# Transformer block: attention and mLSTM heads, then a gated feed-forward layer

A Trainium2 kernel in Tile, and a series of changes to it. Each change is traced through the code, then its result is given.

The kernel normalizes and modulates the rows, projects them, runs windowed attention and mLSTM heads, projects back through w_out, and ends with a gated feed-forward layer and a final norm. Large products split fp32 values into hi and lo parts, which `mm3` joins with three matmuls, and the feed-forward products follow a seven-product block scheme with operands A11 to A22. The feed-forward layer has 44 units, and the printed loop runs all but the last; while unit n multiplies, `beside` prepares the weights of unit n + 1 in a ring of 12 tiles, except that unit 22 reuses those of unit 21, and refills the activations at the turn from one half to the other. TensorE writes PSUM banks, ScalarE and VectorE evacuate and split, GpSimd adds, and SP loads and stores. Tile derives the waits from tile accesses, and pools on the left and right sides reuse the bytes of closed pools tile by tile.

## The inputs

The reference program's inputs, by name, type and shape:

~~~text
x: float32 [1, 2048, 1024]
c: float32 [1, 1024]
w_mod: float32 [1, 1024, 6144]
b_mod: float32 [1, 6144]
g_norm1: float32 [1, 1024]
w_in: float32 [1, 1024, 2832]
conv_w: float32 [1, 3, 1024]
conv_b: float32 [1, 1024]
b_gates: float32 [1, 16]
sink: float32 [1, 8]
g_attn_out: float32 [1, 512]
g_mlstm_out: float32 [1, 512]
w_out: float32 [1, 1024, 1024]
g_norm2: float32 [1, 1024]
w_ffn_in: float32 [1, 1024, 5632]
w_ffn_out: float32 [1, 2816, 1024]
g_final: float32 [1024]
~~~

## The kernel

This version passes the check below. Parts that the changes do not touch are left out, as marked.

~~~python
import math
from collections import deque
from contextlib import ExitStack
from itertools import chain, islice
import concourse.bass as bass
import concourse.tile as tile
from concourse import mybir
from concourse.masks import make_identity
from concourse._compat import with_exitstack
F32 = mybir.dt.float32
F32R = mybir.dt.float32r
BF16 = mybir.dt.bfloat16
I32 = mybir.dt.int32
AF = mybir.ActivationFunctionType
ALU = mybir.AluOpType
MUL, ADD, SUB, MAX, MIN = ALU.mult, ALU.add, ALU.subtract, ALU.max, ALU.min
PSUM = bass.MemoryType.PSUM
DRAM = bass.MemoryType.DRAM
P = 128
T = 2048
D = 1024
KT = D // P
NT = T // P
NB = T // 512
DFF = 2816
HA, KV, HD = 8, 2, 64
HM = 4
EPS = 1e-6
NEG = -1e30
C_QA, C_KA, C_VA, C_QM, C_KM, C_VM, C_OM, C_G = 0, 512, 640, 768, 1280, 1792, 2304, 2816
# ... lines 31 to 35 left out
):
# ... lines 37 to 41 left out
    cp = ctx.enter_context(tc.tile_pool(name="const", bufs=1))
    dp = ctx.enter_context(tc.tile_pool(name="dram", bufs=1, space=DRAM))
    pp = ctx.enter_context(tc.tile_pool(name="psum", bufs=2, space=PSUM))
    def bank(tag, name):
        return pp.tile([P, 512], F32, tag=tag, name=name, bufs={"g": 2, "a": 2, "b": 1, "c": 2, "d": 1}[tag])
    def mm3(o, lh, ll, rh, rl, first, last, skip=False):
        pe.matmul(o, lh, rh, start=first, stop=False, skip_group_check=skip)
        pe.matmul(o, lh, rl, start=False, stop=False, skip_group_check=skip)
        pe.matmul(o, ll, rh, start=False, stop=last, skip_group_check=skip)
    vst_d = dp.tile([T, KV, 2, HD], F32, name="vst_d")
    vaug_d = dp.tile([T, HM, 129], F32, name="vaug_d")
    qk_d = dp.tile([2, HM, NB, P, 512], F32, name="qk_d")
    qst_d = dp.tile([HA, P, T], F32, name="qst_d")
    kst_d = dp.tile([KV, 2, P, T], F32, name="kst_d")
    mxa_d = dp.tile([NT, 512, P], F32, name="mxa_d")
    mxm_d = dp.tile([HM, NT, P, P], F32, name="mxm_d")
    og_d = dp.tile([NT, HM, P, P], F32, name="og_d")
    x1_d = dp.tile([T, D], F32, name="x1_d")
    bc_d = dp.tile([HM, NT, 4, P], F32, name="bc_d")
    gate_d = dp.tile([2, D], F32, name="gate_d")
    hop_d = dp.tile([2, 7, 4, P, 512], F32, name="hop_d")
    wo_d = dp.tile([7, 4, P, 512], F32, name="wo_d")
    a_d = dp.tile([7, DFF // P // 2, P, 2, 512], F32, name="a_d")
    ident = cp.tile([P, P], F32, name="ident")
    make_identity(nc, ident)
    ones_r = cp.tile([P, P], F32R, name="ones_r")
    dve.memset(ones_r.bitcast(F32), 1.0)
    ones = ones_r.bitcast(F32)
    cols = cp.tile([P, 112], F32, name="cols")
    sc_col = cp.tile([P, KT], F32, name="sc_col")
    mod = cp.tile([P, 6, KT], F32, name="mod")
    gs1 = cp.tile([P, KT], F32, name="gs1")
    gs2 = cp.tile([P, KT], F32, name="gs2")
    cvw = cp.tile([P, 3, KT], F32, name="cvw")
    cvb = cp.tile([P, KT], F32, name="cvb")
    gml = cp.tile([P, HM], F32, name="gml")
    O_G1, O_BM, O_G2, O_CB, O_CW, O_GA, O_GM, N_A, N_B = 0, 8, 56, 64, 72, 96, 100, 56, 48
    def rsqrt(pl, v, n, d, tag, bufs=2):
        vv, hh, yi, a = (pl.tile([P, n], dt, tag=tag + i, name=tag + i, bufs=bufs)
# ... lines 81 to 94 left out
    def pull(n=1):
        while n > 0 and fill:
            if next(fill[0], None) is None:
                fill.popleft()
            else:
                n -= 1
    def finish_fill(g):
        while any(f is g for f in fill):
            pull()
    def split(src, hi, lo):
        act.activation(hi, src, AF.Copy)
        dve.tensor_tensor(lo, src, hi.bitcast(F32), SUB)
    xs, s2s = ExitStack(), ExitStack()
    hp = ctx.enter_context(tc.tile_pool(name="big", bufs=1, side="left"))
    def big(i, name, shape=(P, 2, 512), dt=F32R):
        return hp.tile(list(shape), dt, tag=f"big{i}", name=name)
    class Kt:
        def __init__(self, n, name):
            self.t = [[big(8 * n + 4 * z + i, name) for i in range(4)] for z in range(2)]
        def __call__(self, z, k, sl=slice(None)):
            return self.t[z][k // 2][:, k % 2, sl]
    hT = []
    def squares(pl, xt):
        ssq = pl.tile([P, 4], F32, tag="ssq", name="ssq")
        for i in range(4):
            jk = pl.tile([P, D], BF16, tag="junk", name="junk", bufs=1)
            act.activation(jk, xt[i], AF.Square, accum_out=ssq[:, i:i + 1])
        return ssq
    def scaled(xt, r, on_act=False):
        for i in range(4):
            if on_act:
                act.activation(xt[i], xt[i], AF.Copy, scale=r[:, i:i + 1])
            else:
                dve.tensor_scalar(xt[i], xt[i], r[:, i:i + 1], None, MUL)
    def turned(t, xt, k, tag, gs, shift):
        ps = bank(tag, "trn")
        for i in range(4):
            pe.transpose(ps[:, i * P:(i + 1) * P], xt[i][:, k * P:(k + 1) * P], ident)
        act.activation(t, ps, AF.Identity, bias=shift[:, k:k + 1], scale=gs[:, k:k + 1])
    def turned_split(pl, xt, k, gs, shift, dst):
        t = pl.tile([P, 512], F32, tag="ntmp", name="ntmp", bufs=2)
        turned(t, xt, k, "bd"[k % 2], gs, shift)
        dve.tensor_copy(dst(0, k), t)
        dve.tensor_tensor(dst(1, k), t, dst(0, k).bitcast(F32), SUB)
# ... lines 139 to 148 left out
    def mod_sum(pl, m, z, ws_, n_pe):
        acc = pl.tile([P, 512], F32, tag="macc", name="macc")
# ... lines 151 to 157 left out
        if n_pe:
# ... lines 159 to 162 left out
            row = pl.tile([1, 512], F32, tag="mrow", name="mrow", bufs=1)
# ... lines 164 to 174 left out
    def mod_bias(m, z, ps):
        o = O_BM + m * KT + 4 * z
        dve.tensor_tensor(mod[:, m, 4 * z:4 * z + 4], ps[:, :4], cols[:, o:o + 4], ADD)
    wslots = deque()
    def cols_steps(c0):
        pl, i = wslots[0]
        wslots.rotate(-1)
        r = pl.tile([P, D], F32, tag="wraw", name="wraw", bufs=1)
# ... lines 183 to 185 left out
        hi = pl.tile([P, D], F32R, tag=f"w{i}h", name="whi", bufs=1)
        lo = pl.tile([P, D], F32R, tag=f"w{i}l", name="wlo", bufs=1)
# ... lines 188 to 190 left out
    def proj_cols(c0):
        _, w = cols_steps(c0)
        return w
    maskb = cp.tile([P, 2, P], F32, name="maskb")
    s1 = xs.enter_context(tc.tile_pool(name="sx", bufs=2, side="left", reuse_waits="tile"))
    with tc.tile_pool(name="sw", bufs=2, side="right", reuse_waits="tile") as sw:
# ... lines 197 to 200 left out
        c8 = s1.tile([8, P], F32, name="c8", bufs=1)
        rows = [s1.tile([n, P], F32, name="rows", bufs=1) for n in (N_A, N_B)]
# ... lines 203 to 205 left out
        def load_x(n):
            r = []
            for i in range(4):
                t = (big(20 + 4 * n + i, "xt", (P, D), F32) if n in (1, 2) else
                     s1.tile([P, D], F32, tag="x4", name="xt", bufs=4))
# ... lines 211 to 217 left out
        cc8 = s1.tile([P, KT], F32, name="cc8", bufs=1)
        th = s1.tile([P, KT], F32, name="th", bufs=1)
# ... lines 220 to 223 left out
        def columns_of(z, o, n):
            ps = bank("ad"[z], "colps")
            pe.transpose(ps[:, :n], rows[z], ident[:n, :n])
            dve.tensor_copy(cols[:, o:o + n], ps[:, :n])
# ... lines 228 to 233 left out
        bg = sw.tile([P, 16], F32, name="bg", bufs=1)
        act.dma_start(bg, b_gates[0].partition_broadcast(P))
        NA, NV = 272, 384
        wh = sw.tile([P, KT, NA + NV], F32R, name="wnh", bufs=1)
        wl = sw.tile([P, KT, NA + NV], F32R, name="wnl", bufs=1)
        BD = (slice(0, 4), slice(4, 8))
        def scales(z):
            dve.scalar_tensor_tensor(gs1[:, BD[z]], mod[:, 1, BD[z]], 1.0, cols[:, O_G1 + 4 * z:O_G1 + 4 * z + 4], ADD, MUL)
# ... lines 242 to 249 left out
        def split_nat(z, r):
# ... lines 251 to 253 left out
            for i in range(4):
                k, v = 4 * z + i, r[1 + i // 2][:, i % 2]
                act.activation(wh[:, k, 144:], v, AF.Copy)
                (pool, dve)[i % 2].tensor_tensor(wl[:, k, 144:], v, wh[:, k, 144:].bitcast(F32), SUB)
        def norm1(n, xt):
            hT.append(Kt(n, f"hT{n}"))
            scaled(xt, rsqrt(s1, squares(s1, xt), 4, D, "rs"))
            yield True
            for k in range(KT):
                turned_split(s1, xt, k, gs1, mod[:, 0, :], hT[n])
                yield True
        wrow = deque(["big24", "big25", "big26", "big27"])
        def mod_row(m):
            for z in range(2):
                acc = sw.tile([P, 512], F32, tag="macc", name="macc", bufs=1)
                if m in (2, 5):
                    br = (s1 if m == 2 else wp).tile([1, 512], F32, tag="mrow" if m == 2 else "oth", name="brow", bufs=1)
                    sp.dma_start(br, b_mod[:, m * D + z * 512:m * D + (z + 1) * 512])
                for k in range(0, KT, 2):
                    w = (hp if "b" in wrow[0] else sw if "m" in wrow[0] else wp).tile([P, 2, 512], F32, tag=wrow[0], name="wmod", bufs=1)
# ... lines 274 to 281 left out
                hi = sw.tile([P, 512], F32R, tag="macch", name="macch", bufs=1)
                lo = sw.tile([P, 512], F32R, tag="maccl", name="maccl", bufs=1)
# ... lines 284 to 292 left out
                row = sw.tile([P, 512], F32, tag="macch", name="mrow", bufs=1)
# ... lines 294 to 301 left out
        def nat_mm(n, i, pa, pv, ks):
            for o, cs in ((pa[:, :NA], slice(0, NA)), (pv[:, :NV], slice(NA, NA + NV))):
                for k in ks:
                    lh, ll = (hT[n](s, k, slice(i * P, (i + 1) * P)) for s in (0, 1))
                    mm3(o, lh, ll, wh[:, k, cs], wl[:, k, cs], k == 0, k == KT - 1)
                    yield True
# ... lines 308 to 343 left out
        gn = cp.tile([P, 2, 2, HM, NT], F32, name="gn")
        bgv = bg.rearrange("p (d y h) -> p y d h", d=2, y=2)
        vecs = iter(())
        EVERY = ((0, 0, 0, 2), (8, 8, 8, 8), (2, 0, 0, 0), (0, 0, 0, 0))
        for n in range(NB):
# ... lines 349 to 361 left out
            for i in range(4):
# ... lines 363 to 371 left out
                if tt == 8:
# ... lines 373 to 375 left out
                    wp = ctx.enter_context(tc.tile_pool(name="w", bufs=1, side="left", reuse_waits="tile"))
                    wslots.extend([(wp, 0), (wp, 1)])
                    vecs = chain.from_iterable(mod_row(m) for m in range(3, 6))
                vs = sw.tile([P, KV, 2, HD], F32R, tag="vs", name="vs", bufs=1)
                va = sw.tile([P, HM, 129], F32, tag="va", name="va")
# ... lines 381 to 393 left out
    s2 = s2s.enter_context(tc.tile_pool(name="s2", bufs=2, side="right", reuse_waits="tile"))
    rT, wT, eT, dec = (s2.tile([P, P], F32, name=n, bufs=1) for n in ("rT", "wT", "eT", "dec"))
    def proj_mm(ps, w, n):
        for k in range(KT):
            for i in range(3):
                pe.matmul(ps, w[i == 2][:, k, :], hT[n](i == 1, k), start=(k == 0 and i == 0),
                          stop=(k == KT - 1 and i == 2))
                yield True
    def conv_tile(j, h, ws_=None):
# ... lines 403 to 405 left out
        edge = s2.tile([P, 2 * NB], F32, tag="edge", name="edge")
        prev = None
        def finish(a, n):
            t = s2.tile([P, 512], F32, tag="ctanh", name="ctanh")
            act.activation(t, a, AF.Tanh)
            dve.scalar_tensor_tensor(a, t, 1.0, a, ADD, MUL)
            yield True
            sp.dma_start(qk_d[j, h, n], a)
        end = None
        for n in range(NB):
# ... lines 416 to 420 left out
            a = s2.tile([P, 512], F32, tag="cacc", name="cacc", bufs=4)
# ... lines 422 to 435 left out
    def qk_att(pl, tags, j):
        w = proj_cols(C_QA + j * P)
        wait = deque()
        for n in range(NB):
            ps = bank("g", "gps")
# ... lines 441 to 447 left out
            hi = pl.tile([P, 512], F32R, tag=tags[0][0], name="qhi", bufs=tags[0][1])
            lo = pl.tile([P, 512], F32R, tag=tags[1][0], name="qlo", bufs=tags[1][1])
# ... lines 450 to 464 left out
    def o_tiles(heads, blocks, ws_):
        if not ws_:
            ws_.extend(proj_cols(C_OM + h * P) for h in heads)
        for n in blocks:
            for h, w in zip(heads, ws_):
# ... lines 470 to 473 left out
                t = pl.tile([P, 512], F32, tag=tag, name="oth", bufs=1)
# ... lines 475 to 477 left out
    def tick():
        due = [f for k, f in later if k <= 0]
        later[:] = [[k - 1, f] for k, f in later if k > 0]
        for f in due:
            f()
    def load_v(h, n):
        va = s2.tile([P, 4, 129], F32, tag="mv", name="mv", bufs=2)
        sp.dma_start(va, vaug_d[n * 512:(n + 1) * 512, h, :].rearrange("(c p) d -> p c d", p=P))
        return va
    def load_qk(h, j, n):
        t = s2.tile([P, 512], F32, tag="mqk", name="mqk", bufs=4)
        sp.dma_start(t, qk_d[j, h, n])
        return t
    def load_last(h):
        return load_qk(h, 1, NB - 1), load_v(h, NB - 1)
    def mlstm(h, nb, nf, last):
        DS = float(128 ** -0.5)
        row = lambda d, cc: d * 64 + h * NT + cc
        cb = s2.tile([P, NT, 129], F32, tag="cb", name="cb", bufs=1)
        eTv = eT.rearrange("p (d r) -> p d r", d=2)
        def load_bc(cc):
            bc = s2.tile([P, 4, P], F32, tag="bc", name="bc", bufs=3)
            sp.dma_start(bc.rearrange("p j t -> p (j t)"), bc_d[h, cc].rearrange("j t -> (j t)").partition_broadcast(P))
            return bc
        kns = {}
        def k_chunk(k_c, va_c, d, cc):
            kn = kns.get(cc)
            if kn is None:
                tp = bank("a", "ktp")
                pe.transpose(tp[:, :P], k_c, ident)
                kn = kns[cc] = s2.tile([P, P], F32, tag=f"kn{cc}", name="kn", bufs=1)
                act.activation(kn, tp[:, :P], AF.Copy)
            vw = s2.tile([P, 129], F32, tag="vw", name="vw", bufs=3)
# ... lines 511 to 513 left out
        def kv_mm(kn, vw, tag="a"):
            kvp = bank(tag, "kvp")
            pe.matmul(kvp[:, :129], kn, vw, start=True, stop=True)
            return kvp
# ... lines 518 to 544 left out
        def scores(cc):
# ... lines 546 to 553 left out
            ng = s2.tile([P, 2, P], F32, tag="ng", name="ng")
# ... lines 555 to 558 left out
            qs = s2.tile([P, 2, P], F32, tag="qs", name="qs")
# ... lines 560 to 562 left out
            sc = s2.tile([P, 2, P], F32, tag="sc", name="sc")
# ... lines 564 to 566 left out
        def products(cc, sc, qs, va_c, kv, cf):
            n, i = divmod(cc, 4)
            cn = None
            if kv:
                kvp = kv_mm(*kv)
                cn = s2.tile([P, 129], F32, tag="cf", name="cf")
# ... lines 573 to 585 left out
            if i == 0:
                out_[n] = (s2.tile([P, 4, P], F32, tag="hst", name="hst"), s2.tile([P, 4], F32, tag="mssq", name="mssq"))
            hst, ssq = out_[n]
            rd = s2.tile([P, 2], F32, tag="rd", name="rd")
# ... lines 590 to 594 left out
            jk = s2.tile([P, P], BF16, tag="mjk", name="mjk", bufs=1)
# ... lines 596 to 601 left out
        def store(n, hst):
            tp = bank("a", "htp")
            for i in range(4):
                pe.transpose(tp[:, i * P:(i + 1) * P], hst[:, i, :], ident)
            og = s2.tile([P, 512], F32, tag="og", name="og", bufs=1)
            act.activation(og, tp, AF.Copy, scale=gml[:, h:h + 1])
            sp.dma_start(mxm_d[h, 4 * n:4 * n + 4].rearrange("c p t -> p c t"), og.rearrange("p (c t) -> p c t", c=4))
# ... lines 609 to 617 left out
    def att_loads(bi, kv):
# ... lines 619 to 621 left out
        q = s3.tile([P, 4, P], F32R, tag="aq", name="aq")
        sp.dma_start(q.bitcast(F32), qst_d[kv * 4:kv * 4 + 4, :, bi * P:(bi + 1) * P].rearrange("h p t -> p h t"))
        kk = s3.tile([P, 2, 3 * P], F32R, tag="ak", name="ak")
        sp.dma_start(kk[:, :, :nk * P].bitcast(F32), kst_d[kv, :, :, ks].rearrange("z p t -> p z t"))
        v = s3.tile([P, 3, P], F32R, tag="av", name="av", bufs=4)
        sp.dma_start(v[:, :nk, :].bitcast(F32), vst_d[ks, kv].rearrange("(n p) z d -> p n (z d)", p=P))
        return bi, kv, nk, (k0 - bi + 1) * P, q, kk, v
    class Unit:
        def __init__(self, bi, kv, nk, j0, q, kk, v):
            self.bi, self.kv, self.nk, self.j0, self.q, self.kk, self.v = bi, kv, nk, j0, q, kk, v
            self.NK = nk * P
            self.nmx = s3.tile([P, 4], F32, tag="nmx", name="nmx")
            self.rs = s3.tile([P, 4], F32, tag="ars", name="ars")
            self.p, self.pt = [], []
        def score(self, g):
# ... lines 637 to 640 left out
            p = s3.tile([P, 3 * P], F32, tag="ap", name="ap", bufs=8)
# ... lines 642 to 646 left out
        def normalize(self):
            dn = s3.tile([P, 4], F32, tag="adn", name="adn")
# ... lines 649 to 654 left out
        def transpose(self, i):
# ... lines 656 to 660 left out
            hi = s3.tile([P, 512], F32R, tag="apth", name="apth", bufs=3)
            lo = s3.tile([P, 512], F32R, tag="aptl", name="aptl", bufs=3)
            split(tp, hi, lo)
            self.pt.append((hi, lo))
        def values(self, i):
# ... lines 666 to 672 left out
            if i == self.nk - 1:
                t = s3.tile([64, 512], F32, tag="at", name="at")
# ... lines 675 to 678 left out
    gbig = s2.tile([P, NT, 129], F32, tag="cb", name="gates", bufs=1)
    free = iter(range(NT))
    def gt(name, w=1):
        t = gbig[:, next(free), :P]
        return t if w == 1 else t[:, :w]
    def gates():
# ... lines 685 to 702 left out
        rw = s2.tile([1, 3, P], F32, name="rw", bufs=1)
# ... lines 704 to 720 left out
        sr = s2.tile([1, 2, P], F32, name="sr", bufs=1)
        act.activation(sr.rearrange("o j r -> o (j r)"), ps[:1, :2 * P], AF.Copy)
        mn = s2.tile([1, P], F32, name="mn", bufs=1)
# ... lines 724 to 763 left out
    def w_out_load(c_, k):
        r = [s2.tile([P, 2, 256], F32, tag="mqk", name=t, bufs=4) for t in ("bx", "by")]
        for t, k_ in zip(r, (k, k + 4)):
            sp.dma_start(t, w_out[k_ * P:(k_ + 1) * P].rearrange("p (m c) -> p m c", m=2)[:, :, c_ * 256:(c_ + 1) * 256])
        return r
    def w_out_gate(c_):
        gb = (wp.tile([P, 2, 256], F32, tag="oth", name="gb", bufs=1) if c_ else
              s2.tile([P, 2, 256], F32, tag="og", name="gb", bufs=1))
        for m in range(2):
            sp.dma_start(gb[:, m, :], gate_d[0, m * 512 + c_ * 256:m * 512 + (c_ + 1) * 256].partition_broadcast(P))
        return gb
    def w_out_ops():
# ... lines 776 to 780 left out
        for n, (c_, k) in enumerate(at_):
# ... lines 782 to 794 left out
            ta = s2.tile([P, 2, 256], F32, tag="bc", name="ts", bufs=3)
            tb = s2.tile([P, 2, 256], F32, tag="hst", name="ts")
# ... lines 797 to 849 left out
    s3 = s3s.enter_context(tc.tile_pool(name="s3", bufs=2, side="right", reuse_waits="tile"))
    bias = s3.tile([P, HA, 3 * P], BF16, name="abias", bufs=1)
    skb = s3.tile([P, HA], F32, name="skb", bufs=1)
    nsk = s3.tile([P, HA], F32, name="nsk", bufs=1)
    sp.dma_start(skb, sink[0].partition_broadcast(P))
    dve.tensor_scalar(nsk, skb, -1.0, None, MUL)
    dd = s3.tile([P, 3 * P], F32, tag="ap", name="dd", bufs=8)
    d2 = s3.tile([P, 3 * P], F32, tag="ap", name="d2", bufs=8)
# ... lines 858 to 866 left out
    BO = tuple(range(NB))
    TO = [4 * n + i for n in BO for i in range(4)]
# ... lines 869 to 873 left out
    def start_wo(u):
        hl = [[big(4 * u + 2 * z + i, "wo") for i in range(2)] for z in range(2)]
        wo.append(hl)
        for i in range(2):
            sp.dma_start(hl[1][i].bitcast(F32), wo_d[u, 2 * i:2 * i + 2].rearrange("k p t -> p k t"))
    def finish_wo(u):
        for hi, lo in zip(*wo[u]):
            act.activation(hi, lo.bitcast(F32), AF.Copy)
            dve.tensor_tensor(lo, lo.bitcast(F32), hi.bitcast(F32), SUB)
    class Pair:
        def __init__(self, p):
            self.tt = TO[2 * p]
            self.pl = mx if p else w0
            self.ops = []
        def load_a(self):
            self.a = self.pl.tile([P, 2, 4, P], F32, tag="ma", name="ma")
            sp.dma_start(self.a.rearrange("p i k t -> p (i k) t"),
                         mxa_d.rearrange("n (k p) t -> (n k) p t", p=P)[4 * self.tt:4 * self.tt + 8].rearrange("a p t -> p a t"))
        def load_m(self):
            self.m = self.pl.tile([P, 2, 4, P], F32, tag="mm", name="mm")
            for i in range(2):
                sp.dma_start(self.m[:, i], mxm_d[:, self.tt + i].rearrange("h p t -> p h t"))
        def load_gate(self):
            self.og = wp.tile([P, 2, 4, P], F32, tag="wraw", name="og", bufs=1)
            sp.dma_start(self.og.rearrange("p i k t -> p (i k) t"), og_d[self.tt:self.tt + 2].rearrange("i h p t -> p (i h) t"))
        def square(self, i, sq):
            act.activation(sq, self.a[:, i], AF.Square)
            pool.tensor_tensor(sq[:, 0:2], sq[:, 0:2], sq[:, 2:4], ADD)
            pool.tensor_tensor(sq[:, 0], sq[:, 0], sq[:, 1], ADD)
        def diagonal(self, r, dg):
            self.dg = dg
            for i in range(2):
                dve.tensor_scalar(dg[:, i], ident, r[:, i:i + 1], None, MUL)
        def scale(self):
            rb = bank("c", "arb")[:, :256].rearrange("p (i t) -> p i t", i=2)
            for i in range(2):
# ... lines 910 to 914 left out
        def gate(self):
            dve.scalar_tensor_tensor(self.m, self.og, 1.0, self.m, ADD, MUL)
        def sums(self, s2_):
            self.s2 = s2_
            pool.tensor_tensor(self.a21, self.a11, self.a21, SUB)
            pool.tensor_tensor(s2_, self.a22, self.a21, SUB)
        def s1(self):
            pool.tensor_tensor(self.a11, self.s2, self.a11, ADD)
        def s4(self):
            pool.tensor_tensor(self.a12, self.a12, self.s2, SUB)
        def hi(self):
            u = len(self.ops)
            self.f = (self.a11, self.a12, self.s2, self.a11, self.a21, self.a12, self.a22)[u]
            self.ops.append(mring_tile(("mA11", "mA12", "mS2", "mS1", "mS3", "mS4", "mA22")[u]))
            act.activation(self.ops[u][:, 0, :], self.f, AF.Copy)
        def lo(self):
            t = self.ops[-1]
            dve.tensor_tensor(t[:, 1, :], self.f, t[:, 0, :].bitcast(F32), SUB)
        def both(self):
            self.hi()
            self.lo()
    def columns(ps, i, sq):
        pe.matmul(ps[:, i:i + 1], sq[:, 0], ones[:, 0:1], start=True, stop=True)
    w0s = ExitStack()
    w0 = w0s.enter_context(tc.tile_pool(name="w0", bufs=1, side="left", reuse_waits="tile"))
    def first_pair(cur):
        cur.load_a()
        cur.load_m()
        cur.t = t = w0.tile([P, 4, P], F32, name="ms0")
# ... lines 944 to 994 left out
    mx = mxs.enter_context(tc.tile_pool(name="mx", bufs=2, side="right", reuse_waits="tile"))
# ... lines 996 to 998 left out
    def mring_tile(name):
        pl, tag = mring[0]
        mring.rotate(-1)
        return pl.tile([P, 2, 512], F32R, tag=tag, name=name, bufs=1)
    def load_xr(tt):
        xr = mx.tile([P, D], F32, tag="xr", name="xr", bufs=5)
        sp.dma_start(xr, x[tt * P:(tt + 1) * P, :])
        return xr
    def ms2():
        return mx.tile([P, 512], F32, tag="ms2", name="ms2", bufs=1)
    def diag():
        return mx.tile([P, 2, P], F32, tag="dg", name="dg")
# ... lines 1011 to 1029 left out
    w1 = w0s.enter_context(tc.tile_pool(name="w1", bufs=2, side="left", reuse_waits="tile"))
# ... lines 1031 to 1040 left out
    sq = w1.tile([P, 2, 4, P], F32, tag="msq", name="msq", bufs=1)
# ... lines 1042 to 1075 left out
    OPS = ("B11", "B21", "T2", "T1", "T3", "B22", "T4")
    class Rows:
        def __init__(self, p, xr):
            self.xr, self.z, self.cs = xr, p // 2, slice(p % 2 * 256, p % 2 * 256 + 256)
            self.ssq = xd.tile([P, 2], F32, tag="ssq", name="ssq")
            self.t, self.n = [], 0
        def square(self, i):
            jk = xd.tile([P, D], BF16, tag="junk", name="junk", bufs=1)
            act.activation(jk, self.xr[i], AF.Square, accum_out=self.ssq[:, i:i + 1])
        def scale(self, r):
            for i in range(2):
                act.activation(self.xr[i], self.xr[i], AF.Copy, scale=r[:, i:i + 1])
        def new(self):
            return xd.tile([P, 512], F32, tag="n2", name="n2", bufs=9)
        def ops(self, u, k):
            return hop_d[0, OPS.index(u), k:k + 2, :, self.cs].rearrange("k p t -> p k t")
        def put(self, u, k, t):
            sp.dma_start(self.ops(u, k), t.rearrange("p (k t) -> p k t", k=2))
        def turn(self, k):
            t = self.new()
            ps = bank("bd"[self.n % 2], "trn")
# ... lines 1097 to 1103 left out
        def step(self, i):
# ... lines 1105 to 1118 left out
            if i in (16, 21):
                self.b12 = self.turn(g)
            if i in (18, 23):
                self.b22 = self.turn(g + 4)
            if i in (20, 25):
                g = 2 * (i > 20)
                b11, b12, b22 = self.t[g], self.b12, self.b22
                t3 = wp.tile([P, 512], F32, tag="oth", name="n3", bufs=1) if g else self.new()
# ... lines 1127 to 1140 left out
    def norm2(hh, z, tags, lead):
        n = BO[2 * hh + z]
        xt = [xp.tile([P, D], F32, tag="xt", name="x1t", bufs=4) for _ in range(4)]
        for i in range(4):
            sp.dma_start(xt[i], x1_d[(4 * n + i) * P:(4 * n + i + 1) * P, :])
        op = {o: hop_d[hh, i] for i, o in enumerate(OPS)}
        new = lambda: xp.tile([P, 512], F32, tag="n2", name="n2", bufs=5)
        for _ in range(lead):
            yield True
        ssq = xp.tile([P, 4], F32, tag="ssq", name="ssq")
        for i in range(4):
            jk = xp.tile([P, D], BF16, tag="junk", name="junk", bufs=1)
            act.activation(jk, xt[i], AF.Square, accum_out=ssq[:, i:i + 1])
            yield True
        r = rsqrt(xp, ssq, 4, D, "rs")
        yield True
        yield True
        for i in range(4):
            act.activation(xt[i], xt[i], AF.Copy, scale=r[:, i:i + 1])
            yield True
        if z == 0:
            for k in range(KT):
                t = new()
                turned(t, xt, k, tags[k % 2], gs2, mod[:, 3, :])
                yield True
                sp.dma_start(op["B11" if k < 4 else "B21"][k % 4], t)
        else:
            for k in range(4):
                b11, b21, b12, b22, t3 = (new() for _ in range(5))
                sp.dma_start(b11, op["B11"][k])
                sp.dma_start(b21, op["B21"][k])
                turned(b12, xt, k, tags[0], gs2, mod[:, 3, :])
                yield True
                turned(b22, xt, k + 4, tags[1], gs2, mod[:, 3, :])
                yield True
                dve.tensor_tensor(t3, b22, b12, SUB)
                dve.tensor_tensor(b12, b12, b11, SUB)
                dve.tensor_tensor(b11, b22, b12, SUB)
                yield True
                dve.tensor_tensor(b21, b21, b11, SUB)
                for o, t in (("B22", b22), ("T3", t3), ("T1", b12), ("T2", b11)):
                    sp.dma_start(op[o][k], t)
                yield True
                sp.dma_start(op["T4"][k], b21)
    def refill_ops(hh):
        hls = []
        def start(u):
            hls.append([[big(4 * u + 2 * z + i, OPS[u]) for i in range(2)] for z in range(2)])
            for i in range(2):
                sp.dma_start(hls[u][1][i].bitcast(F32), hop_d[hh, u, 2 * i:2 * i + 2].rearrange("k p t -> p k t"))
        def finish(u):
            for hi, lo in zip(*hls[u]):
                act.activation(hi, lo.bitcast(F32), AF.Copy)
                dve.tensor_tensor(lo, lo.bitcast(F32), hi.bitcast(F32), SUB)
        return hls, finish, start
    ring = deque([("big", f"big{i}") for i in range(28, 32)] + [("w", f"w{i}{z}") for i in (1, 0) for z in "hl"]
                 + [("ff", f"r{i}") for i in range(4)])
    pools = {"w": wp, "big": hp}
    def ring_tile(name, shape=(P, 2, 512)):
        pl, tag = ring[0]
        ring.rotate(-1)
        return pools[pl].tile(list(shape), F32R, tag=tag, name=name, bufs=1)
    def load_raw(j, early=False):
        v = lambda t: t.rearrange("p (k c) -> p k c", c=P)
        g = wp.tile([P, D], F32, tag="wraw", name="graw", bufs=1)
        a21 = wp.tile([P, 512], F32, tag="oth", name="A21", bufs=1)
        a22 = (xd.tile([P, 512], F32, tag="n2", name="A22r", bufs=9) if early else
               pools["ff"].tile([P, 512], F32, tag="tm", name="A22r", bufs=2))
        cg, cu = (slice(o + j * P, o + (j + 1) * P) for o in (0, DFF))
        sp.dma_start(v(g), w_ffn_in[:, cg].rearrange("(k p) c -> p k c", p=P))
        sp.dma_start(v(a21), w_ffn_in[0:512, cu].rearrange("(k p) c -> p k c", p=P))
        sp.dma_start(v(a22), w_ffn_in[512:1024, cu].rearrange("(k p) c -> p k c", p=P))
        return g, a21, a22
    def weights(raw, early=False):
        g, a21, a22 = raw
        a11, a12 = g[:, :512], g[:, 512:]
        ws_ = {}
        def part(n, f):
            t = ws_[n] = ring_tile(n)
            act.activation(t[:, 0, :], f, AF.Copy)
            dve.tensor_tensor(t[:, 1, :], f, t[:, 0, :].bitcast(F32), SUB)
        f1, f2 = (xd.tile([P, 512], F32, tag="n2", name="sf", bufs=9) if early else
                  pools["ff"].tile([P, 512], F32, tag="sf", name="sf", bufs=2) for _ in range(2))
        pool.tensor_tensor(f1, a21, a22, ADD)
        pool.tensor_tensor(f2, f1, a11, SUB)
        part("A11", a11)
        yield True
        part("A12", a12)
        pool.tensor_tensor(a21, a11, a21, SUB)
        yield True
        pool.tensor_tensor(a12, a12, f2, SUB)
        part("S2", f2)
        yield True
        part("S1", f1)
        yield True
        part("S3", a21)
        yield True
        part("S4", a12)
        yield True
        part("A22", a22)
        yield [ws_[n] for n in ("A11", "A12", "S2", "S1", "S3", "S4", "A22")]
    NPR, KH, raws, put_off = NT // 2, DFF // P // 2, [], []
    xds = ExitStack()
    HI, LO = (5, 12, 17, 19, 21, 23, 25), (5, 13, 18, 20, 22, 24, 26)
    FIRST = (1, 2, 5, 8, 16, 20, 24)
    rows = None
    for p in range(NPR):
# ... lines 1248 to 1250 left out
        if p == NPR - 1:
            hop, finish_op, refill = refill_ops(0)
            def after(u):
                if u == 6:
                    raws.append(load_raw(KH, True))
                refill(u)
                if u > 2:
                    finish_op(u - 3)
            first_w = weights(first_raw, True)
        fill.append(out_proj(cur, xr0, after))
        for i in range(28):
# ... lines 1262 to 1276 left out
            if p == 0:
# ... lines 1278 to 1285 left out
                if i == 14:
                    w0s.close()
                    xd = xds.enter_context(tc.tile_pool(name="xd", bufs=2, side="left", reuse_waits="tile"))
            if nx2:
                if i == 2:
                    sq = [(xd.tile([P, 512], F32, tag="n2", name="msq", bufs=9) if p else
                           w1.tile([P, 512], F32, tag="sq", name="msq")).rearrange("p (k t) -> p k t", k=4) for _ in range(2)]
# ... lines 1293 to 1334 left out
    xp = ctx.enter_context(tc.tile_pool(name="xp", bufs=2, side="left", reuse_waits="tile"))
    with tc.tile_pool(name="ff", bufs=1, side="right", reuse_waits="tile") as ff:
        NJ = DFF // P
        def ot(name, shape=(P, 512), dt=F32):
            return ff.tile(list(shape), dt, tag="ot", name=name, bufs=6)
        AOP = {o: i for i, o in enumerate(("A11", "A12", "S4", "A22", "S1", "S2", "S3"))}
        kept = {}
        late = []
        def stores():
            for d, t in late:
                sp.dma_start(d, t)
            late.clear()
        def pair(hh, j, ws_, hop, after=lambda u: None, then=lambda u: None):
            def prod(u, ps, first=False):
                w, (hi, lo) = ws_[u], hop[u]
                for k in range(4):
                    ks = slice(k * P, (k + 1) * P)
                    mm3(ps, w[:, 0, ks], w[:, 1, ks], hi[k // 2][:, k % 2, :], lo[k // 2][:, k % 2, :],
                        first and k == 0, k == 3, True)
                after(u)
            def store(o, t):
                late.append((a_d[AOP[o], j % KH, :, hh, :], t))
            half = j // KH
            stores()
            s1_, g0, t0, u2, c5, u3 = (ot(n) for n in ("s1", "g0", "t0", "u2", "c5", "u3"))
            ps1, ps2, ps5 = bank("g", "fp"), bank("c", "fp"), bank("a", "fp")
            prod(0, ps1, True)
            act.activation(s1_, ps1, AF.Copy)
            then(0)
            prod(1, ps2, True)
            dve.tensor_tensor(g0, ps2, s1_, ADD)
            act.activation(t0, g0, AF.Tanh, scale=0.5)
            dve.scalar_tensor_tensor(g0, t0, 1.0, g0, ADD, MUL)
# ... lines 1368 to 1370 left out
            then(2)
# ... lines 1372 to 1379 left out
            dve.tensor_tensor(u2, ps5, u2, ADD)
            act.activation(t0, u2, AF.Tanh, scale=0.5)
            dve.scalar_tensor_tensor(u2, t0, 1.0, u2, ADD, MUL)
            then(5)
            prod(6, ps1)
            a0, a1 = u3, c5
            if not kept:
                a0, a1 = (ff.tile([P, 512], F32, tag=f"ka{i}", name=f"ka{i}", bufs=1) for i in range(2))
            pool.tensor_tensor(a1, c5, u2, MUL)
            dve.tensor_tensor(a0, ps1, g0, MUL)
            store(("A11", "A12")[half], a0)
            if half:
                store("A22", a1)
            if half == 0:
                pool.tensor_tensor(u2, a0, a1, SUB)
                store("S3", u2)
            then(6)
            if not kept:
                kept[half] = a0, a1
                return
            kept[half] = a0, a1
            (a11, a21), (a12, a22) = kept[0], kept[1]
            s1_, s2_, s4_ = (a21, a11, u2) if half else (a21, g0, a12)
            pool.tensor_tensor(s1_, a21, a22, ADD)
            store("S1", s1_)
            pool.tensor_tensor(s2_, s1_, a11, SUB)
# ... lines 1406 to 1408 left out
            kept.clear()
        pools["ff"] = ff
        pools["xp"] = xp
        norms = deque([norm2(1, 0, "bd", 4), norm2(1, 1, "bd", 1)])
        JO = [m * KH + j for j in range(KH) for m in range(2)]
        units = [(0, j) for j in JO] + [(1, j) for j in reversed(JO)]
        wseq = deque(JO[2:] + JO[-2::-1])
        raw, = raws
        for n, (hh, j) in enumerate(units[:-1]):
            ws_, turn = nxt_w, n == NJ - 1
            start = lambda u: None
            if turn:
                hop1, finish_op, start = refill_ops(1)
                assert not norms
            else:
                more_w = weights(raw)
            STEPS = (0, 0, 0, 2, 2, 1, 2) if n == 0 else (0, 0, 1, 1, 2, 2, 1)
            def beside(u):
                nonlocal nxt_w, raw
                if n == 0 and u < 3:
                    finish_op(u + 4)
                if n == NJ and u < 2:
                    finish_op(u + 5)
                if turn:
                    if u > 1:
                        finish_op(u - 2)
                    return
                for _ in range(STEPS[u]):
                    nxt_w = next(more_w)
                if u == 6 and wseq:
                    raw = load_raw(wseq.popleft())
                if n > 1 and u in (1, 3, 5) and norms and next(norms[0], None) is None:
                    norms.popleft()
            pair(hh, j, ws_, hop, start, beside)
            if turn:
                hop = hop1
        aring = deque([("ff", f"r{i}") for i in range(4)] + [("w", f"w{i}{z}") for i in (1, 0) for z in "hl"])
        wring = deque([("xp", "xt")] * 4)
        def from_ring(rg, name, shape):
            pl, tag = rg[0]
            rg.rotate(-1)
            return pools[pl].tile(list(shape), F32R, tag=tag, name=name, bufs=4 if tag == "xt" else 1)
        def raw_a(u, k):
            ah, al = (from_ring(aring, n, (P, D)) for n in ("ah", "al"))
            sp.dma_start(al.bitcast(F32), a_d[AOP[u], KH - 1 - k].rearrange("p h t -> p (h t)"))
            return ah, al
        def split_a(ah, al):
            act.activation(ah, al.bitcast(F32), AF.Copy)
            dve.tensor_tensor(al, al.bitcast(F32), ah.bitcast(F32), SUB)
            return ah, al
        def load_a(u, k):
            return split_a(*raw_a(u, k))
        def split_w(f):
            w = from_ring(wring, "w2", (P, 2, 512))
            act.activation(w[:, 0, :], f, AF.Copy)
            dve.tensor_tensor(w[:, 1, :], f, w[:, 0, :].bitcast(F32), SUB)
            return w
        W2 = [{}, {}, {}]
        W11, W12, W22 = range(3)
        def load_w2(b, k):
            if b < 2:
                if k < 2:
                    t = xp.tile([P, 512], F32, tag="n2", name="w2n", bufs=5)
                else:
                    if b == 0:
                        W2[2][k, "x"] = big(k, "w2x", dt=F32)
                    t = W2[2][k, "x"][:, b, :]
            elif k == NJ // 2 - 1:
                t = wp.tile([P, 512], F32, tag="oth", name="w2o", bufs=1)
# ... lines 1478 to 1485 left out
        def load_w21(k):
            sp.dma_start(W2[1][k], w_ffn_out[(NJ - 1 - k) * P:(NJ - k) * P, 0:512])
# ... lines 1488 to 1508 left out
        def operands(u, k):
            if u == "A11":
                load_w2(W11, k)
            if u == "S2":
                load_w2(W22, k)
            a = load_a(u, k)
            w = op_w(u, k)
            if u == "A11" :
                load_w2(W12, k)
            return a, w
        g2h = wp.tile([P, D], F32, tag="wraw", name="g2h", bufs=1)
# ... lines 1520 to 1536 left out
        deps = xp.tile([P, 1], F32, name="deps", bufs=1)
        dve.memset(deps, D * EPS)
        gfb = [ff.tile([P, 512], F32, tag="sf", name="gfb", bufs=2) for _ in range(2)]
        for m in range(2):
            sp.dma_start(gfb[m], g_final[m * 512:(m + 1) * 512].partition_broadcast(P))
        M = (slice(0, 512), slice(512, 1024))
        ra, rb = [], []
        def x1_row(tt, slot):
            t = big(slot, "x1r", (P, D), F32)
            sp.dma_start(t, x1_d[tt * P:(tt + 1) * P, :])
            return t
        def root(v0, v1):
            vv, hh, yi, a = (xp.tile([P, 1], dt, tag="fr" + i, name="fr" + i, bufs=2)
# ... lines 1550 to 1558 left out
        def square(z, m, o):
            jk = xp.tile([P, D], BF16, tag="junk", name="junk", bufs=1)
            act.activation(jk[:, M[m]], z[:, M[m]], AF.Square, accum_out=o)
        def row1(i):
            tt = TO[8 * (i // 4) + 4 + i % 4]
            xr = x1_row(tt, i % 2)
            z = rb[i]
            dve.tensor_tensor(z, z, xr, ADD)
            ssq = xp.tile([P, 2], F32, tag="fssq", name="fssq")
            jk = xp.tile([P, D], BF16, tag="junk", name="junk", bufs=1)
# ... lines 1569 to 1573 left out
        sq0 = [xp.tile([P, 2], F32, tag="fssq0", name="fssq0", bufs=8) for _ in range(8)]
        def row0(i):
            xr = x1_row(TO[8 * (i // 4) + i % 4], i % 2)
            dve.tensor_tensor(ra[i], ra[i], xr, ADD)
        def row0_half(i, m, ps):
            z = ra[i][:, M[m]]
            dve.tensor_tensor(z, z, ps, ADD)
            square(ra[i], m, sq0[i][:, m:m + 1])
        def evac(u, i, ps):
            if u == "A11":
                ra.append(big(16 + i, "ra", (P, D), F32))
            if u == "S3":
                rb.append(big(24 + i, "rb", (P, D), F32))
            a, b = (t[i] if i < len(t) else None for t in (ra, rb))
            if u in ("A11", "S2", "S3", "A22"):
                z, m = {"A11": (a, 0), "S2": (a, 1), "S3": (b, 1), "A22": (b, 0)}[u]
                dve.tensor_tensor(z[:, M[m]], ps, g2h[:, M[m]], MUL)
            elif u == "S1":
# ... lines 1592 to 1596 left out
            else:
                row0_half(i, 0, ps)
                tt = TO[8 * (i // 4) + i % 4]
                r = root(sq0[i][:, 0:1], sq0[i][:, 1:2])
                act.activation(a[:, M[1]], a[:, M[1]], AF.Copy, scale=r[:, 0:1])
                dve.scalar_tensor_tensor(a[:, M[0]], a[:, M[0]], r[:, 0:1], gfb[0], MUL, MUL)
                sp.dma_start(out[tt * P:(tt + 1) * P, :], a)
        eight = "gacbdcag"
        FIRST = ("A11", "S1", "A12")
        for u in ("A11", "S2", "S3", "A22", "S1", "S4", "A12"):
            KL = 7 if u == "A12" else 2
            if u in FIRST:
                ps = [bank(b, "fo") for b in eight]
            if u == "A12":
                wring.extend([("big", f"big{i}") for i in range(11, 16)])
            def mms(i, k, a, w):
                is_ = slice(i * P, (i + 1) * P)
                mm3(ps[i], a[0][:, is_], a[1][:, is_], w[:, 0, :], w[:, 1, :],
                    u in FIRST and k == 0, k == KH - 1, True)
            for k in range(KH - KL):
                a, w = early.pop(0) if early else operands(u, k)
                for i in range(8):
                    mms(i, k, a, w)
# ... lines 1620 to 1623 left out
            if u == "A12":
                aring.extendleft(("big", f"big{31 - i}") for i in range(8))
            tail = [operands(u, k) for k in range(KH - KL, KH)]
            for i in range(8):
                for k, (a, w) in enumerate(tail):
                    mms(i, KH - KL + k, a, w)
                evac(u, i, ps[i])
        hand.close()
_INS = ['x', 'c', 'w_mod', 'b_mod', 'g_norm1', 'w_in', 'conv_w', 'conv_b', 'b_gates', 'sink',
        'g_attn_out', 'g_mlstm_out', 'w_out', 'g_norm2', 'w_ffn_in', 'w_ffn_out', 'g_final']
_OUTS = [((1, 2048, 1024), 'float32')]
def kernel(**inputs):
# ... lines 1636 to 1639 left out
    from concourse.bass_utils import run_bass_kernel_spmd as _run
    nc = _bacc.Bacc("TRN2", target_bir_lowering=False, num_devices=1, dynamic_dma_scratch_size=1024)
    arrays, args = {}, []
    for name in _INS:
        a = _np.ascontiguousarray(inputs[name])
        arrays[f"in_{name}_dram"] = a
        args.append(nc.dram_tensor(f"in_{name}_dram", a.shape, _mybir.dt.from_np(a.dtype), kind="ExternalInput").ap())
    for i, (shape, dtype) in enumerate(_OUTS):
        dt = _mybir.dt.from_np(_np.dtype(dtype))
        args.append(nc.dram_tensor(f"out_{i}_dram", shape, dt, kind="ExternalOutput").ap())
# ... lines 1650 to 1655 left out
~~~

## The check

Each version is built for the chip and then run in the instruction-level simulator with its race detector on. The run must end, and the outputs must be finite and agree with the reference within bounds. A version can fail by a data race (a PSUM bank conflict among them), a semaphore race, a deadlock, NaN or inf, wrong values, a read of memory that it has not written, or a refusal by the build. The simulator fills memory that was never written with NaN and refuses most reads of bytes that still belong to an earlier tile. Tile gives a tile its slot at its first write; tiles of one tag take their slots in the order in which the code first writes them, while other ready work may be reordered; a deadlock over slots is found when the kernel is built.

## Change 1, to the kernel above

~~~diff
--- before.py
+++ after.py
@@ -1140,7 +1140,7 @@
                     self.put(*o)
     def norm2(hh, z, tags, lead):
         n = BO[2 * hh + z]
-        xt = [xp.tile([P, D], F32, tag="xt", name="x1t", bufs=4) for _ in range(4)]
+        xt = [pools["ff"].tile([P, D], F32, tag="xt", name="x1t", bufs=4) for _ in range(4)]
         for i in range(4):
             sp.dma_start(xt[i], x1_d[(4 * n + i) * P:(4 * n + i + 1) * P, :])
         op = {o: hop_d[hh, i] for i, o in enumerate(OPS)}
@@ -1188,13 +1188,13 @@
             hls.append([[big(4 * u + 2 * z + i, OPS[u]) for i in range(2)] for z in range(2)])
             for i in range(2):
                 sp.dma_start(hls[u][1][i].bitcast(F32), hop_d[hh, u, 2 * i:2 * i + 2].rearrange("k p t -> p k t"))
-        def finish(u):
-            for hi, lo in zip(*hls[u]):
+        def finish(u, part=slice(None)):
+            for hi, lo in list(zip(*hls[u]))[part]:
                 act.activation(hi, lo.bitcast(F32), AF.Copy)
                 dve.tensor_tensor(lo, lo.bitcast(F32), hi.bitcast(F32), SUB)
         return hls, finish, start
     ring = deque([("big", f"big{i}") for i in range(28, 32)] + [("w", f"w{i}{z}") for i in (1, 0) for z in "hl"]
-                 + [("ff", f"r{i}") for i in range(4)])
+                 + [("xp", f"r{i}") for i in range(4)])
     pools = {"w": wp, "big": hp}
     def ring_tile(name, shape=(P, 2, 512)):
         pl, tag = ring[0]
@@ -1211,7 +1211,7 @@
         sp.dma_start(v(a21), w_ffn_in[0:512, cu].rearrange("(k p) c -> p k c", p=P))
         sp.dma_start(v(a22), w_ffn_in[512:1024, cu].rearrange("(k p) c -> p k c", p=P))
         return g, a21, a22
-    def weights(raw, early=False):
+    def weights(raw, early=False, last_first=False):
         g, a21, a22 = raw
         a11, a12 = g[:, :512], g[:, 512:]
         ws_ = {}
@@ -1363,11 +1363,11 @@
             then(0)
             prod(1, ps2, True)
             dve.tensor_tensor(g0, ps2, s1_, ADD)
-            act.activation(t0, g0, AF.Tanh, scale=0.5)
-            dve.scalar_tensor_tensor(g0, t0, 1.0, g0, ADD, MUL)
             then(1)
             prod(2, ps1)
             act.activation(u2, ps1, AF.Copy)
+            act.activation(t0, g0, AF.Tanh, scale=0.5)
+            dve.scalar_tensor_tensor(g0, t0, 1.0, g0, ADD, MUL)
             then(2)
             prod(3, ps5, True)
             act.activation(c5, ps5, AF.Copy)
@@ -1413,6 +1413,9 @@
         JO = [m * KH + j for j in range(KH) for m in range(2)]
         units = [(0, j) for j in JO] + [(1, j) for j in reversed(JO)]
         wseq = deque(JO[2:] + JO[-2::-1])
+        A, B, BOTH = slice(0, 1), slice(1, 2), slice(0, 2)
+        REFILL = {3: [(0, BOTH)], 4: [(1, BOTH)], 5: [(2, BOTH)], 6: [(3, A)], 7: [(3, B), (4, A)],
+                  8: [(4, B), (5, A)], 9: [(5, B), (6, A)], 10: [(6, B)]}
         raw, = raws
         for n, (hh, j) in enumerate(units[:-1]):
             ws_, turn = nxt_w, n == NJ - 1
@@ -1421,17 +1424,16 @@
                 hop1, finish_op, start = refill_ops(1)
                 assert not norms
             else:
-                more_w = weights(raw)
+                more_w = weights(raw, False, n == 0)
             STEPS = (0, 0, 0, 2, 2, 1, 2) if n == 0 else (0, 0, 1, 1, 2, 2, 1)
             def beside(u):
                 nonlocal nxt_w, raw
                 if n == 0 and u < 3:
                     finish_op(u + 4)
-                if n == NJ and u < 2:
-                    finish_op(u + 5)
+                if turn or n == NJ:
+                    for o, part in REFILL.get(u + 7 * (n == NJ), ()):
+                        finish_op(o, part)
                 if turn:
-                    if u > 1:
-                        finish_op(u - 2)
                     return
                 for _ in range(STEPS[u]):
                     nxt_w = next(more_w)
@@ -1442,8 +1444,8 @@
             pair(hh, j, ws_, hop, start, beside)
             if turn:
                 hop = hop1
-        aring = deque([("ff", f"r{i}") for i in range(4)] + [("w", f"w{i}{z}") for i in (1, 0) for z in "hl"])
-        wring = deque([("xp", "xt")] * 4)
+        aring = deque([("w", f"w{i}{z}") for i in (1, 0) for z in "hl"] + [("xp", f"r{i}") for i in range(4)])
+        wring = deque([("big", f"big{i}") for i in (29, 30, 31, 28)])
         def from_ring(rg, name, shape):
             pl, tag = rg[0]
             rg.rotate(-1)
@@ -1583,7 +1585,8 @@
             if u == "A11":
                 ra.append(big(16 + i, "ra", (P, D), F32))
             if u == "S3":
-                rb.append(big(24 + i, "rb", (P, D), F32))
+                rb.append(big(24 + i, "rb", (P, D), F32) if i < 4 else
+                          ff.tile([P, D], F32, tag="xt", name="rb", bufs=4))
             a, b = (t[i] if i < len(t) else None for t in (ra, rb))
             if u in ("A11", "S2", "S3", "A22"):
                 z, m = {"A11": (a, 0), "S2": (a, 1), "S3": (b, 1), "A22": (b, 0)}[u]
@@ -1622,7 +1625,8 @@
                 if u == "S1" and 0 < k <= 8:
                     row0(k - 1)
             if u == "A12":
-                aring.extendleft(("big", f"big{31 - i}") for i in range(8))
+                aring.extendleft(("ff", "xt") if i is None else ("big", f"big{i}")
+                                 for i in (None, None, 1, 0, 27, 26, 25, 24))
             tail = [operands(u, k) for k in range(KH - KL, KH)]
             for i in range(8):
                 for k, (a, w) in enumerate(tail):
~~~

This change moves the norm2 rows from xp to ff and the ring's r0 to r3 from ff to xp, rebuilds aring, wring and rb's slots, splits the refill's finish, adds a last_first argument, and delays a tanh. Two things are to be checked: whether hi and lo of each refilled operand are complete before prod reads them, and whether A22r can be read before an xp tile needs its bytes.

In the turn unit, n = 21, `REFILL` splits operands 0, 1 and 2 whole at u = 3, 4 and 5 and half of 3 at u = 6. Unit 22 completes 3 at u = 0, 4 at u = 1, 5 at u = 2 and 6 at u = 3. Its `prod(u)` reads operand u, so each split stands ahead of its read.

The early A22r lies in xd. Unit 0's weights hold big28 to big31, w1h, w1l and w0h. Unit 1's A11, A12, S2, S1, S3, S4 and A22 therefore get w0l, r0 to r3, big28 and big29; `last_first` is passed, but the body of `weights` does not use it. r0 to r3 are xp's first tiles, 4 KiB each over xd's n2 buffers.

The copy into the one over A22r waits for A22r's last read, `part("A22", a22)`. That read comes later on ScalarE, whose written order `tc.manual_schedule` fixes here. `part("S4", a12)` is stuck there too, so graw keeps the one wraw slot, and the next `load_raw`, at u == 6, never gets it.

Verdict: it deadlocks.

Result: the version deadlocked.

~~~text
DeadlockException: Deadlock detected!
Tile graw_12098 (needed by I-12101, InstDMACopy from kernel.py::1210) is waiting for a slot of tag 'wraw' of pool 'w' (bufs=1); all of that tag's slots are held by graw_11926.
If the tiles on a line above must be live at the same time, raise bufs= for their tag or give some of them another tag.
  line 1654, in kernel: with _tile.TileContext(nc) as tc:
~~~

## Change 2, to the kernel above

~~~diff
--- before.py
+++ after.py
@@ -1140,7 +1140,7 @@
                     self.put(*o)
     def norm2(hh, z, tags, lead):
         n = BO[2 * hh + z]
-        xt = [xp.tile([P, D], F32, tag="xt", name="x1t", bufs=4) for _ in range(4)]
+        xt = [pools["ff"].tile([P, D], F32, tag="xt", name="x1t", bufs=4) for _ in range(4)]
         for i in range(4):
             sp.dma_start(xt[i], x1_d[(4 * n + i) * P:(4 * n + i + 1) * P, :])
         op = {o: hop_d[hh, i] for i, o in enumerate(OPS)}
@@ -1188,13 +1188,13 @@
             hls.append([[big(4 * u + 2 * z + i, OPS[u]) for i in range(2)] for z in range(2)])
             for i in range(2):
                 sp.dma_start(hls[u][1][i].bitcast(F32), hop_d[hh, u, 2 * i:2 * i + 2].rearrange("k p t -> p k t"))
-        def finish(u):
-            for hi, lo in zip(*hls[u]):
+        def finish(u, part=slice(None)):
+            for hi, lo in list(zip(*hls[u]))[part]:
                 act.activation(hi, lo.bitcast(F32), AF.Copy)
                 dve.tensor_tensor(lo, lo.bitcast(F32), hi.bitcast(F32), SUB)
         return hls, finish, start
     ring = deque([("big", f"big{i}") for i in range(28, 32)] + [("w", f"w{i}{z}") for i in (1, 0) for z in "hl"]
-                 + [("ff", f"r{i}") for i in range(4)])
+                 + [("xp", f"r{i}") for i in range(4)])
     pools = {"w": wp, "big": hp}
     def ring_tile(name, shape=(P, 2, 512)):
         pl, tag = ring[0]
@@ -1211,7 +1211,7 @@
         sp.dma_start(v(a21), w_ffn_in[0:512, cu].rearrange("(k p) c -> p k c", p=P))
         sp.dma_start(v(a22), w_ffn_in[512:1024, cu].rearrange("(k p) c -> p k c", p=P))
         return g, a21, a22
-    def weights(raw, early=False):
+    def weights(raw, early=False, last_first=False):
         g, a21, a22 = raw
         a11, a12 = g[:, :512], g[:, 512:]
         ws_ = {}
@@ -1223,6 +1223,8 @@
                   pools["ff"].tile([P, 512], F32, tag="sf", name="sf", bufs=2) for _ in range(2))
         pool.tensor_tensor(f1, a21, a22, ADD)
         pool.tensor_tensor(f2, f1, a11, SUB)
+        if last_first:
+            part("A22", a22)
         part("A11", a11)
         yield True
         part("A12", a12)
@@ -1237,7 +1239,8 @@
         yield True
         part("S4", a12)
         yield True
-        part("A22", a22)
+        if not last_first:
+            part("A22", a22)
         yield [ws_[n] for n in ("A11", "A12", "S2", "S1", "S3", "S4", "A22")]
     NPR, KH, raws, put_off = NT // 2, DFF // P // 2, [], []
     xds = ExitStack()
@@ -1363,11 +1366,11 @@
             then(0)
             prod(1, ps2, True)
             dve.tensor_tensor(g0, ps2, s1_, ADD)
-            act.activation(t0, g0, AF.Tanh, scale=0.5)
-            dve.scalar_tensor_tensor(g0, t0, 1.0, g0, ADD, MUL)
             then(1)
             prod(2, ps1)
             act.activation(u2, ps1, AF.Copy)
+            act.activation(t0, g0, AF.Tanh, scale=0.5)
+            dve.scalar_tensor_tensor(g0, t0, 1.0, g0, ADD, MUL)
             then(2)
             prod(3, ps5, True)
             act.activation(c5, ps5, AF.Copy)
@@ -1413,6 +1416,9 @@
         JO = [m * KH + j for j in range(KH) for m in range(2)]
         units = [(0, j) for j in JO] + [(1, j) for j in reversed(JO)]
         wseq = deque(JO[2:] + JO[-2::-1])
+        A, B, BOTH = slice(0, 1), slice(1, 2), slice(0, 2)
+        REFILL = {3: [(0, BOTH)], 4: [(1, BOTH)], 5: [(2, BOTH)], 6: [(3, A)], 7: [(3, B), (4, A)],
+                  8: [(4, B), (5, A)], 9: [(5, B), (6, A)], 10: [(6, B)]}
         raw, = raws
         for n, (hh, j) in enumerate(units[:-1]):
             ws_, turn = nxt_w, n == NJ - 1
@@ -1421,17 +1427,16 @@
                 hop1, finish_op, start = refill_ops(1)
                 assert not norms
             else:
-                more_w = weights(raw)
+                more_w = weights(raw, False, n == 0)
             STEPS = (0, 0, 0, 2, 2, 1, 2) if n == 0 else (0, 0, 1, 1, 2, 2, 1)
             def beside(u):
                 nonlocal nxt_w, raw
                 if n == 0 and u < 3:
                     finish_op(u + 4)
-                if n == NJ and u < 2:
-                    finish_op(u + 5)
+                if turn or n == NJ:
+                    for o, part in REFILL.get(u + 7 * (n == NJ), ()):
+                        finish_op(o, part)
                 if turn:
-                    if u > 1:
-                        finish_op(u - 2)
                     return
                 for _ in range(STEPS[u]):
                     nxt_w = next(more_w)
@@ -1442,8 +1447,8 @@
             pair(hh, j, ws_, hop, start, beside)
             if turn:
                 hop = hop1
-        aring = deque([("ff", f"r{i}") for i in range(4)] + [("w", f"w{i}{z}") for i in (1, 0) for z in "hl"])
-        wring = deque([("xp", "xt")] * 4)
+        aring = deque([("w", f"w{i}{z}") for i in (1, 0) for z in "hl"] + [("xp", f"r{i}") for i in range(4)])
+        wring = deque([("big", f"big{i}") for i in (29, 30, 31, 28)])
         def from_ring(rg, name, shape):
             pl, tag = rg[0]
             rg.rotate(-1)
@@ -1583,7 +1588,8 @@
             if u == "A11":
                 ra.append(big(16 + i, "ra", (P, D), F32))
             if u == "S3":
-                rb.append(big(24 + i, "rb", (P, D), F32))
+                rb.append(big(24 + i, "rb", (P, D), F32) if i < 4 else
+                          ff.tile([P, D], F32, tag="xt", name="rb", bufs=4))
             a, b = (t[i] if i < len(t) else None for t in (ra, rb))
             if u in ("A11", "S2", "S3", "A22"):
                 z, m = {"A11": (a, 0), "S2": (a, 1), "S3": (b, 1), "A22": (b, 0)}[u]
@@ -1622,7 +1628,8 @@
                 if u == "S1" and 0 < k <= 8:
                     row0(k - 1)
             if u == "A12":
-                aring.extendleft(("big", f"big{31 - i}") for i in range(8))
+                aring.extendleft(("ff", "xt") if i is None else ("big", f"big{i}")
+                                 for i in (None, None, 1, 0, 27, 26, 25, 24))
             tail = [operands(u, k) for k in range(KH - KL, KH)]
             for i in range(8):
                 for k, (a, w) in enumerate(tail):
~~~

This change swaps norm2's rows and the ring's r0 to r3 between xp and ff, rebuilds aring, wring and rb's slots, staggers the refill, delays a tanh, and splits A22 first in one unit. Two things are to be checked: whether A22r is read before an xp tile needs its bytes, and whether the slots that aring and wring name are released before their new tiles must be written.

In unit 0 `weights(raw, False, n == 0)` reads A22r in f1's add and then in `part("A22", a22)`, ahead of `part("A11", a11)`. Unit 0's own weights took 7 of the ring's 12 places, big28 to w0h, so A22 goes to w0l in wp, and f1 lies in ff's sf. Neither is an xp tile. r0 to r3 follow for A11, A12, S2 and S1, so any wait for A22r's bytes is on reads that stand ahead. Later loads put A22r in ff's tm.

Unit 22 reuses unit 21's weights, so 42 sets precede the last unit's and use 294 = 24 * 12 + 6 places. The last unit's weights thus hold w0h, w0l, r0 to r3 and big28, and those of the unit before held r3, big28 to big31, w1h and w1l. Matmuls of `prod` read them and need no aring or wring tile, so every slot frees.

A12's tail has 7 steps: 14 of aring's 16 places and 7 of wring's 9, each once. The front ones, big24 to big27, big0, big1 and two xt, held rb and x1r rows, while A12's `evac` touches ra.

Verdict: it passes the check.

Result: the version passed the check.

## Change 3, to the kernel above

~~~diff
--- before.py
+++ after.py
@@ -1140,7 +1140,7 @@
                     self.put(*o)
     def norm2(hh, z, tags, lead):
         n = BO[2 * hh + z]
-        xt = [xp.tile([P, D], F32, tag="xt", name="x1t", bufs=4) for _ in range(4)]
+        xt = [pools["ff"].tile([P, D], F32, tag="xt", name="x1t", bufs=4) for _ in range(4)]
         for i in range(4):
             sp.dma_start(xt[i], x1_d[(4 * n + i) * P:(4 * n + i + 1) * P, :])
         op = {o: hop_d[hh, i] for i, o in enumerate(OPS)}
@@ -1194,7 +1194,7 @@
                 dve.tensor_tensor(lo, lo.bitcast(F32), hi.bitcast(F32), SUB)
         return hls, finish, start
     ring = deque([("big", f"big{i}") for i in range(28, 32)] + [("w", f"w{i}{z}") for i in (1, 0) for z in "hl"]
-                 + [("ff", f"r{i}") for i in range(4)])
+                 + [("xp", f"r{i}") for i in range(4)])
     pools = {"w": wp, "big": hp}
     def ring_tile(name, shape=(P, 2, 512)):
         pl, tag = ring[0]
@@ -1363,11 +1363,11 @@
             then(0)
             prod(1, ps2, True)
             dve.tensor_tensor(g0, ps2, s1_, ADD)
-            act.activation(t0, g0, AF.Tanh, scale=0.5)
-            dve.scalar_tensor_tensor(g0, t0, 1.0, g0, ADD, MUL)
             then(1)
             prod(2, ps1)
             act.activation(u2, ps1, AF.Copy)
+            act.activation(t0, g0, AF.Tanh, scale=0.5)
+            dve.scalar_tensor_tensor(g0, t0, 1.0, g0, ADD, MUL)
             then(2)
             prod(3, ps5, True)
             act.activation(c5, ps5, AF.Copy)
@@ -1442,8 +1442,8 @@
             pair(hh, j, ws_, hop, start, beside)
             if turn:
                 hop = hop1
-        aring = deque([("ff", f"r{i}") for i in range(4)] + [("w", f"w{i}{z}") for i in (1, 0) for z in "hl"])
-        wring = deque([("xp", "xt")] * 4)
+        aring = deque([("xp", f"r{i}") for i in range(4)] + [("w", f"w{i}{z}") for i in (1, 0) for z in "hl"])
+        wring = deque([("big", f"big{i}") for i in range(28, 32)])
         def from_ring(rg, name, shape):
             pl, tag = rg[0]
             rg.rotate(-1)
@@ -1583,7 +1583,8 @@
             if u == "A11":
                 ra.append(big(16 + i, "ra", (P, D), F32))
             if u == "S3":
-                rb.append(big(24 + i, "rb", (P, D), F32))
+                rb.append(big(24 + i, "rb", (P, D), F32) if i < 4 else
+                          ff.tile([P, D], F32, tag="xt", name="rb", bufs=4))
             a, b = (t[i] if i < len(t) else None for t in (ra, rb))
             if u in ("A11", "S2", "S3", "A22"):
                 z, m = {"A11": (a, 0), "S2": (a, 1), "S3": (b, 1), "A22": (b, 0)}[u]
@@ -1622,7 +1623,8 @@
                 if u == "S1" and 0 < k <= 8:
                     row0(k - 1)
             if u == "A12":
-                aring.extendleft(("big", f"big{31 - i}") for i in range(8))
+                aring.extendleft(("ff", "xt") if i is None else ("big", f"big{i}")
+                                 for i in (None, None, 1, 0, 27, 26, 25, 24))
             tail = [operands(u, k) for k in range(KH - KL, KH)]
             for i in range(8):
                 for k, (a, w) in enumerate(tail):
~~~

This change moves norm2's rows from xp to ff and the ring's r0 to r3 from ff to xp, repoints aring, wring and half of rb, and delays the tanh of g0. Two things are to be checked: whether the A12 tail's a tiles in ff's xt and the big slots follow their earlier tiles' last reads, and whether A22r can be read before xp's r tiles need its bytes.

A12 has KL = 7, so its tail takes 14 of aring's 8 + 8 places, each once. `extendleft` reverses its list: big24 to big27, big0, big1 and two xt come first. Before that big24 to big27 held rb[0] to rb[3], xt held rb[4] to rb[7], and big0 and big1 held x1r rows. Their readers are row arithmetic that needs no A12 operand, and A12's branch of `evac` works on ra. These slots free in order.

A22r of `load_raw(KH, True)` is in xd. Unit 0's weights took big28 to w0h, so unit 1's A11 goes to w0l, A12, S2, S1 and S3 to r0 to r3, S4 to big28 and A22 to big29. Now r0 to r3 are xp's first tiles, 16 KiB over xd's n2 buffers.

The copy into the r tile over A22r waits for `part("A22", a22)`, which is later on ScalarE, whose written order `tc.manual_schedule` fixes here. `part("S4", a12)`, a reader of graw, is behind it too. The one wraw slot stays held, and the `load_raw` at u == 6 cannot start.

Verdict: it deadlocks.

Result: the version deadlocked.

~~~text
DeadlockException: Deadlock detected!
Tile graw_12098 (needed by I-12101, InstDMACopy from kernel.py::1210) is waiting for a slot of tag 'wraw' of pool 'w' (bufs=1); all of that tag's slots are held by graw_11926.
If the tiles on a line above must be live at the same time, raise bufs= for their tag or give some of them another tag.
  line 1652, in kernel: with _tile.TileContext(nc) as tc:
~~~

## Change 4, on top of change 2

~~~diff
--- before.py
+++ after.py
@@ -1188,8 +1188,8 @@
             hls.append([[big(4 * u + 2 * z + i, OPS[u]) for i in range(2)] for z in range(2)])
             for i in range(2):
                 sp.dma_start(hls[u][1][i].bitcast(F32), hop_d[hh, u, 2 * i:2 * i + 2].rearrange("k p t -> p k t"))
-        def finish(u, part=slice(None)):
-            for hi, lo in list(zip(*hls[u]))[part]:
+        def finish(u):
+            for hi, lo in zip(*hls[u]):
                 act.activation(hi, lo.bitcast(F32), AF.Copy)
                 dve.tensor_tensor(lo, lo.bitcast(F32), hi.bitcast(F32), SUB)
         return hls, finish, start
@@ -1416,9 +1416,6 @@
         JO = [m * KH + j for j in range(KH) for m in range(2)]
         units = [(0, j) for j in JO] + [(1, j) for j in reversed(JO)]
         wseq = deque(JO[2:] + JO[-2::-1])
-        A, B, BOTH = slice(0, 1), slice(1, 2), slice(0, 2)
-        REFILL = {3: [(0, BOTH)], 4: [(1, BOTH)], 5: [(2, BOTH)], 6: [(3, A)], 7: [(3, B), (4, A)],
-                  8: [(4, B), (5, A)], 9: [(5, B), (6, A)], 10: [(6, B)]}
         raw, = raws
         for n, (hh, j) in enumerate(units[:-1]):
             ws_, turn = nxt_w, n == NJ - 1
@@ -1433,10 +1430,11 @@
                 nonlocal nxt_w, raw
                 if n == 0 and u < 3:
                     finish_op(u + 4)
-                if turn or n == NJ:
-                    for o, part in REFILL.get(u + 7 * (n == NJ), ()):
-                        finish_op(o, part)
+                if n == NJ and u < 2:
+                    finish_op(u + 5)
                 if turn:
+                    if u > 1:
+                        finish_op(u - 2)
                     return
                 for _ in range(STEPS[u]):
                     nxt_w = next(more_w)
~~~

This change removes the REFILL table and the part argument, so that finish_op again splits a whole operand per call, one per step from u = 2 of the turn unit. Two things are to be checked: whether each operand of hop1 is loaded by start and split by finish_op before prod reads it, and whether each hi tile is written only after the old operand's last matmul.

Unit 21 is the turn. Each `prod(u)` ends in `after(u)`, here `start(u)`, which loads operand u's two lo tiles from `hop_d[hh, u, ...]`; `assert not norms` shows that both norm2 generators have issued their stores. `beside(u)` splits operand u - 2, so u = 2 to 6 split 0 to 4, each two products after its load. Unit 22 splits 5 at u = 0 and 6 at u = 1. Its `prod(0)` to `prod(4)` follow all of unit 21, and `prod(5)` and `prod(6)` follow those two steps, so every read comes after its split.

Operand u's hi tiles are big 4u and 4u + 1, and its lo tiles 4u + 2 and 4u + 3, with bufs=1. The old hop carries the same tags. `units` has 22 pairs with hh = 0, so unit 21's `prod(u)` holds the last matmuls on old operand u. The hi write stands behind them in the code, and its slot is granted on the old tile's release. Those matmuls read no new tile, so no circle can form.

Verdict: it passes the check.

Result: the version passed the check.
